# A change to a kernel

A Trainium2 kernel in raw Bass. Each change is traced through the code before it is run; then its result is given, and at the end why.

## The inputs

From the reference program:

~~~python
D_MODEL = 1024
BATCH = 1
SEQ = 512
DEPTH = 1
HEAD_DIM = 128
HEADS_PER_GROUP = 4
ATTN_GROUPS = ((128, 1), (512, 4), (2048, 16))
N_ATTN_GROUPS = len(ATTN_GROUPS)
ATTN_HEADS = HEADS_PER_GROUP * N_ATTN_GROUPS
ATTN_QK_WIDTH = ATTN_HEADS * HEAD_DIM
ATTN_OUT_WIDTH = HEADS_PER_GROUP * HEAD_DIM
BLOCK = 128
ROPE_THETA = 500000.0
ROPE_DIM = HEAD_DIM // 4
SSM_WIDTH = 512
SSM_GROUP = 16
SSM_GROUPS = SSM_WIDTH // SSM_GROUP
SSM_STATE = 64
DT_MIN = 0.001
DT_MAX = 0.1
D_FF = -(-8 * D_MODEL // (3 * 256)) * 256
PLE_DIM = 256
EPS = 1e-6
IN_WIDTH = 3 * ATTN_QK_WIDTH + SSM_WIDTH + 2 * D_MODEL
D_RNN = 1280
RNN_BLOCK = 64
N_RNN_BLOCKS = D_RNN // RNN_BLOCK
CONV_WIDTH = 4
LRU_C = 8.0
N_HEADS_MLA = 16
QK_NOPE = 64
QK_ROPE = 32
V_HEAD = 64
Q_LORA = 384
KV_LORA = 256
ROPE_THETA_2 = 10000.0
Q_BLOCK = 128
D_FF_2 = 2816
FFN_CONV = 3
D_IN = D_RNN + Q_LORA + KV_LORA + QK_ROPE + 2 * D_MODEL
_drawn_inputs = setup_inputs
def setup_inputs(seed=0):
    out = dict(first_inputs(seed))
    for name, value in second_inputs(seed + 1).items():
        if name != "x":
            out[name + "_2"] = value
    return out
def setup_inputs(seed=0):
    import zlib
    import numpy as np
    out = dict(_drawn_inputs(seed))
    spreads = {}
    factors = {'g_mix': 4.196,
     'a_re': 64.0,
     'a_im': 3.316,
     'log_dt': 3.399,
     'b_re': 4.681,
     'b_im': 4.644,
     'c_re': 4.599,
     'c_im': 4.662,
     'b_ada_2': 3.9,
     'norm1_g_2': 8.0,
     'conv_b_2': 7.179,
     'b_gate_a_2': 64.0,
     'b_gate_x_2': 59.294,
     'q_norm_g_2': 8.0,
     'w_uq_2': 2.888,
     'kv_norm_g_2': 8.0,
     'norm2_g_2': 8.0,
     'ffn_conv_b_2': 34.467,
     'final_g_2': 7.57}
    for name, (base, spread) in spreads.items():
        noise = np.random.default_rng([zlib.crc32(name.encode()), seed]).standard_normal(out[name].shape)
        drawn = base * np.exp(spread * noise) if base else spread * noise
        out[name] = __import__('jax').numpy.asarray(drawn.astype(out[name].dtype))
    for name, factor in factors.items():
        out[name] = (out[name] * factor).astype(out[name].dtype)
    return out
~~~

## The kernel

This version passes the check below. Parts that the changes do not touch are left out, as marked.

~~~python
import math
from contextlib import ExitStack
import numpy as np
import concourse.bass as bass
from concourse import mybir
F32 = mybir.dt.float32
F32R = mybir.dt.float32r
BF16 = mybir.dt.bfloat16
I32 = mybir.dt.int32
ALU = mybir.AluOpType
ACT = mybir.ActivationFunctionType
AX = mybir.AxisListType.X
ADD, SUB, MUL, MAX, MIN = ALU.add, ALU.subtract, ALU.mult, ALU.max, ALU.min
T = 512
CB = 8
W = CB * 128
# ... lines 17 to 25 left out
SMALL = [("g_mix", 8), ("g_ffn", 8), ("g_final", 8), ("n1", 8), ("n2", 8), ("gf2", 8), ("b_ada", 48),
         ("convw", 40), ("convb", 10), ("ba", 10), ("bx", 10), ("lru", 10), ("qg", 3), ("kg", 2),
         ("fcw", 132), ("fcb", 44), ("dskip", 4), ("are", 16), ("aim", 16), ("ldt", 16),
# ... lines 29 to 34 left out
NSMALL = _o
HALF, S_N1, S_N2, S_GF = 94, 32, 40, 48
ST_M, ST_D, ST_1, ST_2, ST_R1, ST_R12, ST_V2, ST_K, ST_Q, ST_N3, ST_F, ST_SP, ST_MM, ST_MD = (
# ... lines 38 to 44 stand in the diff
        "angles": "ang ang1 ang2 rel wts lru_a mod pow bpad masks",
        "residual": "h_out h_fd h_pg h_o2 h_dn x2 fin",
        "gated": "ap ga_ev mg fu_ev pr_ev mg2_ev mg2 ua",
# ... lines 48 to 54 stand in the diff
class Counts:
    def __init__(self, nc, ctx):
        self.nc, self.ctx = nc, ctx
# ... lines 58 to 63 left out
    def sig(self, kind, *key, by=1):
        name = SHARED.get(kind, kind)
        n = self.total.get(name, 0) + by
        self.total[name] = n
        if (kind,) + key in self.value:
            raise ValueError(f"{kind} {key} twice")
        self.value[(kind,) + key] = n
        return self.sem(kind), by
    def at(self, kind, *key):
        if self.known is None:
            return self.sem(kind), 1
        return self.sem(kind), self.known[(kind,) + key]
    def start(self):
        self.known, self.value, self.total = self.value, {}, {}
class Dry:
    def op(self, *a, **k):
        return self
    then_inc = wait_ge = matmul = transpose = activation = tensor_tensor = tensor_scalar = op
# ... lines 82 to 87 stand in the diff
YJ = range(22, 26)
Y_OP = [(26 + j, 22 + j) for j in range(4)]
LOW, HIGH, BB, CCP, PP, BL, CP, TT, BT, U4 = 30, 31, 32, 33, 34, (35, 36), 37, 40, (41, 42), 43
ER, EI, RW, DEC, BREP = 44, 45, 46, 47, (75, 76)
GR, GI, W1, W2, W3, H1, H2, Y4 = 48, 49, 50, 26, 27, 28, 29, 27
QT, KT, VT, VN, PT_, PR = (51, 54), (52, 55), (53, 56), (57, 58), (61, 62), (59, 60)
# ... lines 94 to 112 left out
QL, KL = [(49, 50), (30, 31), (72, 73)], [(32, 33), (47, 48)]
# ... lines 114 to 131 left out
def program(nc, blocks, wst, xT, pT, small, consts, pos1, pos2, cT, wadaT, bcmp, ccmp, gblk, spare, spare2, us, ys, out):
    ctx = ExitStack()
    with ctx:
# ... lines 135 to 141 left out
        ones = sb("ones", [128, 128])
# ... lines 143 to 155 left out
        B = [ctx.enter_context(nc.psum_tensor(f"bank{i}", [128, 512], F32))[:, :] for i in range(8)]
        counts = Counts(nc, ctx)
        sig, at = counts.sig, counts.at
        def now(kind):
            return counts.sem(kind), counts.total[kind]
        def F(i, n=1):
            return tf[i] if n == 1 else wide[i]
        def R(i):
            return tr[i]
        def col(name, i=0, n=1):
            return sm[:, SOFF[name] + i:SOFF[name] + i + n]
        def half(ap, c):
            return ap[:, 256 * c:256 * c + 256].rearrange("p (i c) -> p i c", i=16)
        first, done = {}, {}
        def made(name, m):
            return at("blk", done[name, m])
# ... lines 172 to 181 left out
        def tensor(e):
            count = [0]
            def blk(name, k, m, bank, hi, lo, start, stop):
                n = count[0]
                count[0] += 1
                c = n // CB
                if n % CB == 0:
# ... lines 189 to 192 left out
                o = c % NHL * W + n % CB * 128
                e.matmul(bank, whi[:, o:o + 128], hi, start=start, stop=False)
                e.matmul(bank, whi[:, o:o + 128], lo, start=False, stop=False)
                e.matmul(bank, wlo[:, o:o + 128], hi, start=False, stop=stop).then_inc(*sig("blk", n))
            def proj(name, m, bank, ops, ks=None, k0=0, need=None):
                for k in range(len(ops)) if ks is None else ks:
                    if need:
                        e.wait_ge(*at("oplo", need, k))
                    hi, lo = ops[k]
                    blk(name, k0 + k, m, bank, R(hi), R(lo), k == 0, k == len(ops) - 1)
            def proj2(a, ma, ba, b, mb, bb, ops, need, k0=0):
                for k in range(len(ops)):
# ... lines 205 to 211 stand in the diff
                ins.then_inc(*sig("tot", name))
            def spread(name, dg, bank):
                e.wait_ge(*at("dg", name))
                e.matmul(bank, ones[:, :], F(dg), start=True, stop=True).then_inc(*sig("rb", name))
            def turn(bank, tile, n, kind, *key):
                for c in range(n):
# ... lines 218 to 232 stand in the diff
                return at("gate", s - 36)
            def score(b, part):
                h, g = b // 3, b % 3
                q, k = F(QT[b % 2]), F(KT[b % 2])
                bank = B[2 + part]
                if part == 0:
# ... lines 239 to 245 left out
                if g == 0:
                    parts = [[(0, 0, 128, m_diag), (1, 128, 256, m_prev)], [(2, 0, 256, m_prev), (3, 256, 256, m_prev)]][part]
# ... lines 248 to 253 left out
                ins.then_inc(*sig("sc", b, part))
            def values(b):
                g = b % 3
                e.wait_ge(*at("pt1" if g == 0 else "pt0", b))
                vn, p0, p1 = F(VN[b % 2]), F(PT_[0]), F(PT_[1])
# ... lines 259 to 269 left out
            def ssm_turn(j):
                e.wait_ge(*at("bl", j))
                if j:
                    e.wait_ge(*at("ssm_t", j - 1))
                for c in range(2):
                    turn(B[5 + c], BL[c], 4, "bTp", j, c)
            def ssm_direct(j):
                e.wait_ge(*at("cp", j))
                e.wait_ge(*at("brep", j, 1))
                if j:
                    e.wait_ge(*at("y4", j - 1))
# ... lines 281 to 286 left out
            def ssm_b(j):
                e.wait_ge(*at("bT", j, 1))
# ... lines 289 to 294 left out
            def ssm_c(j):
                e.wait_ge(*at("T", j, 3))
# ... lines 297 to 303 left out
            def rows(kind, g):
                bank = B[2 + g]
                if kind:
                    e.wait_ge(*at("rows_sb", 0, g))
# ... lines 308 to 323 left out
            for a in range(17):
# ... lines 325 to 327 left out
                if not 0 <= j < 4:
                    phase = None
# ... lines 330 to 336 stand in the diff
                    if att and part == 1 and b % 3 == 0:
                        score(b, 1)
                    if att and part == 2 and b % 3 == 0:
                        e.wait_ge(*at("p", b, 1))
                        turn(B[3], PR[1], 4, "ptr1", b)
                    proj("in", m, B[s % 2], N1, range(4, 8))
                    if part == 0:
                        if att:
                            e.wait_ge(*at("v_sb", b))
# ... lines 346 to 348 left out
                    if part == 1 and phase == 0:
                        ssm_turn(j)
                    if part == 1 and phase == 1:
                        ssm_direct(j)
                    if part == 1 and att:
                        e.wait_ge(*at("vn", b))
                        e.wait_ge(*at("p", b, 0))
                        turn(B[4], PR[0], 3 if b % 3 == 0 else 4, "ptr0", b)
                    if part == 2:
# ... lines 358 to 363 left out
                    if a == 13 and part < 2:
# ... lines 365 to 392 left out
            for hf in range(2):
# ... lines 394 to 400 left out
                for k in range(11):
                    if k == 0:
                        ba, bb = bank("h_fd", hf, 0), bank("h_fd", hf, 1)
                    e.wait_ge(*at("oplo", "fa", 11 * hf + k))
# ... lines 405 to 444 left out
            for hf in range(2):
                bs = [bank("uv_a" if j % 2 else "uv_v", hf, j) for j in range(4)]
                for k in range(2):
# ... lines 448 to 455 left out
                    if hf == 0:
                        e.wait_ge(*at("oplo", "kl", k))
                    hi, lo = KL[k]
                    for j in range(4):
# ... lines 460 to 463 left out
                        e.matmul(bs[j], R(hi)[:, js], wlo[:, o:o + 512], start=False, stop=k == 1).then_inc(*sig("blk", n + j))
# ... lines 465 to 469 left out
            def up_q(h, ks):
                if ks[0] == 0:
                    if h == 0:
                        e.wait_ge(*at("pr_ev", 4))
                        for k in range(3):
                            e.wait_ge(*at("oplo", "ql", k))
# ... lines 476 to 485 left out
            def fill(n):
                for f in range(fills[0], fills[0] + n):
                    if f % 8 == 0 and f < 64:
                        if f:
                            e.wait_ge(*at("gmla", f // 8 - 1))
# ... lines 491 to 523 left out
            def mtimes(h, kb):
# ... lines 525 to 527 left out
                if kb == 0 and h % 2 == 0 and h:
                    e.wait_ge(*at("oplo", "ym", h // 2 - 1))
                if h == 0 and kb == 0:
                    e.wait_ge(*at("uv_v", 1, 2))
                    e.wait_ge(*at("uv_a", 1, 3))
# ... lines 533 to 554 left out
            def first_pm():
# ... lines 556 to 560 left out
                if f % 2 == 0:
                    e.wait_ge(*at("oplo", "ym", f // 2))
# ... lines 563 to 628 left out
            for hf in range(2):
                for m in range(11 * hf, 11 * hf + 11):
                    ba, bb = bank2(p, "cv_g", m), bank2(p + 1, "cv_u", m)
                    p += 2
                    if m == 0:
                        proj2("up", m, ba, "up", 22 + m, bb, N1, "n3")
                    else:
                        proj("up", m, ba, N1)
                        proj("up", 22 + m, bb, N1)
                ba, bb = bank2(p, "h_dn", hf, 0), bank2(p + 1, "h_dn", hf, 1)
                for k in range(11):
                    e.wait_ge(*at("oplo", "ua", 11 * hf + k))
                    proj("dn", (hf, 0), ba, ACTS2, [k], 11 * hf)
                    proj("dn", (hf, 1), bb, ACTS2, [k], 11 * hf)
                for m in range(2, 8):
                    proj("dn", (hf, m), bank2(p + m, "h_dn", hf, m), ACTS2, k0=11 * hf)
# ... lines 645 to 647 left out
        def scalar(e):
            ready = [0]
            def prep(b):
                for c in range(ready[0], min(b // CB + 3, NCHUNK)):
                    e.wait_ge(*at("w%d" % (c % NRAW), c))
                    if c >= NHL:
                        e.wait_ge(*at("blk", CB * (c - NHL + 1) - 1))
                    e.activation(whi[:, c % NHL * W:(c % NHL + 1) * W], raw[:, c % NRAW * W:(c % NRAW + 1) * W],
                                 ACT.Copy).then_inc(*sig("hi", c))
                    ready[0] = c + 1
            def start_of(name, m):
# ... lines 659 to 692 stand in the diff
                if g:
                    parts = [(n, n * 128, 128) for n in range(4)]
                else:
                    parts = [[(0, 0, 128), (1, 128, 256)], [(2, 0, 256), (3, 256, 256)]][part]
                e.wait_ge(*at("neg", b, part))
                for n, o, w in parts:
                    c = ST_D + g * 16 + n * 4 + h
                    ins = e.activation(F(PR[part])[:, o:o + w], B[2 + part][:, o:o + w], ACT.Exp, scale=SCALE,
                                       bias=scl[:, 4 * (b % 2) + n:4 * (b % 2) + n + 1], accum_out=stat[:, c:c + 1])
                ins.then_inc(*sig("p", b, part))
            def gate(j):
                e.wait_ge(*made("in", 40 + j))
                e.activation(F(GATE[j]), B[j % 2], ACT.Copy if j < 7 else ACT.Sigmoid).then_inc(*sig("gate", j))
            def rows(kind, g):
# ... lines 707 to 710 left out
                e.activation(nat(F(ROWS[kind][g])[0:4, :], d), src, ACT.Copy).then_inc(*sig("rows_sb", kind, g))
            def attn_hi(h):
                e.wait_ge(*at("at_sum", h))
                e.activation(R(AT[h][0]), F(O[0][h]), ACT.Copy).then_inc(*sig("ophi", "at", h))
            def ssm_b(j):
                for c in range(2):
                    e.wait_ge(*at("bTp", j, c))
                    e.activation(F(BT[c]), B[5 + c], ACT.Copy).then_inc(*sig("bT", j, c))
# ... lines 719 to 724 left out
            def ssm_direct(j):
                e.wait_ge(*at("direct", j))
                t, b7 = (x.rearrange("p (k c) -> p k c", k=4) for x in (F(TT), B[7]))
                for r in range(4):
                    rs, o = slice(32 * r, 32 * r + 32), 32 * (3 - r)
                    e.activation(t[rs, :, o:128], b7[rs, :, 0:128 - o], ACT.Copy).then_inc(*sig("T", j, r))
            def ssm_y(j):
                e.wait_ge(*at("c", j))
                e.activation(F(Y4), B[7], ACT.Copy).then_inc(*sig("y4", j))
            for a in range(17):
# ... lines 735 to 749 left out
                if 1 <= a <= 12:
                    d = DIL[b % 3]
                    e.wait_ge(*made("in", 24 + b % 3 * 4 + b // 3))
                    e.activation(perm(F(VT[b % 2]), d), nat(B[(3 * b + 2) % 2], d), ACT.Copy).then_inc(*sig("v_sb", b))
# ... lines 754 to 757 left out
                if a == 14:
                    for g in range(3):
                        e.wait_ge(*at("rel", g))
                        e.activation(F(ROWS[0][g])[0:4, :], F(ROWS[0][g])[0:4, :], ACT.Exp, scale=SCALE).then_inc(*sig("rex", g))
                if a == 16:
                    attn_hi(2)
                if a < 12:
                    d = DIL[a % 3]
                    start_of("in", 12 + m0)
                    e.wait_ge(*made("in", m0))
                    if a:
                        e.wait_ge(*at("ropek", a - 1))
                    e.activation(F(RN)[0:32, :], B[3 * a % 2][0:32, :], ACT.Copy).then_inc(*sig("qn", a))
                    e.activation(perm(F(QT[a % 2]), d), nat(B[3 * a % 2], d), ACT.Copy).then_inc(*sig("q_sb", a))
# ... lines 772 to 774 left out
                if att:
                    e.wait_ge(*at("vtr", b))
                    e.activation(F(VN[b % 2]), B[4], ACT.Copy).then_inc(*sig("vn", b))
# ... lines 778 to 781 left out
                if a == 15:
                    attn_hi(0)
                    for y in range(4):
                        e.wait_ge(*at("yt", y))
                        e.activation(F(U[y]).rearrange("p (c r) -> p r c", r=4), F(YJ[y]).rearrange("p (r c) -> p r c", r=4),
                                     ACT.Gelu_apprx_tanh).then_inc(*sig("gelu", y))
                    for y in range(4):
                        e.wait_ge(*at("gelu", y))
                        e.activation(R(Y_OP[y][0]), F(U[y]), ACT.Copy).then_inc(*sig("ophi", "y", y))
                if a == 16:
                    attn_hi(3)
                if a < 12:
                    start_of("in", 24 + m0)
                    e.wait_ge(*made("in", 12 + m0))
                    e.activation(F(RN)[32:64, :], B[(3 * a + 1) % 2][0:32, :], ACT.Copy).then_inc(*sig("kn", a))
                    e.activation(perm(F(KT[a % 2]), d), nat(B[(3 * a + 1) % 2], d), ACT.Copy).then_inc(*sig("k_sb", a))
# ... lines 798 to 829 left out
            for m in range(8):
                start_of("gb", m)
                if m:
                    e.wait_ge(*at("mg", m - 1))
                    e.activation(R(N1[m - 1][0]), F(GATE[m - 1]), ACT.Copy).then_inc(*sig("ophi", "mg", m - 1))
                start_of("ga", m)
                e.wait_ge(*made("gb", m))
# ... lines 837 to 840 left out
            e.activation(R(N1[7][0]), F(GATE[7]), ACT.Copy).then_inc(*sig("ophi", "mg", 7))
            prep(first.get(("out", 0), 0) + 8)
            for k in range(2):
                e.wait_ge(*at("pT%d" % k))
                e.activation(R(P_OP[k][0]), F(P_RAW[k]), ACT.Copy).then_inc(*sig("ophi", "pl", k))
# ... lines 846 to 1029 left out
            def fill(n):
                f0 = fills[0]
                fills[0] += n
                for m in range(8):
                    if f0 < 8 * m + 8 <= f0 + n:
                        e.wait_ge(*made("in2", 24 + m))
                        e.activation(F(GMLA[m]), B[2], ACT.Copy).then_inc(*sig("gmla", m))
            def ym_hi(j):
                e.wait_ge(*at("mpv", 2 * j + 1, 3))
                e.activation(R(YM[j][0]), B[7], ACT.Copy).then_inc(*sig("ophi", "ym", j))
# ... lines 1040 to 1075 left out
            for m in range(8):
                if m >= 2:
                    start_of("pm", m)
                e.wait_ge(*at("gmla", m))
                e.activation(F(GMLA[m]), F(GMLA[m]), ACT.Sigmoid).then_inc(*sig("gmla_s", m))
                if m:
                    e.wait_ge(*at("mg2", m - 1))
                    e.activation(R(NN[m - 1][0]), F(GMLA[m - 1]), ACT.Copy).then_inc(*sig("ophi", "mg2", m - 1))
            prep(first.get(("out2", 0), 0))
            e.wait_ge(*at("mg2", 7))
            e.activation(R(NN[7][0]), F(GMLA[7]), ACT.Copy).then_inc(*sig("ophi", "mg2", 7))
# ... lines 1087 to 1093 left out
            for k in range(8):
                e.wait_ge(*at("w", "n3", k))
                e.activation(R(N1[k][0]), F(CU[k % 3]), ACT.Identity, bias=mod[:, 24 + k:25 + k]).then_inc(*sig("ophi", "n3", k))
            prep(first.get(("up", 0), 0) + 8)
            p = 0
            for hf in range(2):
                for m in range(11 * hf, 11 * hf + 11):
                    if m:
                        start_of("up", m)
                    if m % 11:
                        e.wait_ge(*at("ua", m - 1))
                        e.activation(R(ACTS2[(m - 1) % 11][0]), F(CG[(m - 1) % 3]), ACT.Copy).then_inc(*sig("ophi", "ua", m - 1))
                    e.wait_ge(*made("up", m))
                    if m >= 3:
                        e.wait_ge(*at("oplo", "ua", m - 3))
                    e.activation(F(CG[m % 3]), B[p % 4], ACT.Identity, bias=col("fcb", m), scale=col("fcw", 88 + m)).then_inc(
# ... lines 1110 to 1114 left out
                    e.wait_ge(*made("up", 22 + m))
                    e.activation(F(CU[m % 3]), B[(p + 1) % 4], ACT.Identity, bias=col("fcb", 22 + m),
                                 scale=col("fcw", 110 + m)).then_inc(*sig("cv1", m))
# ... lines 1118 to 1121 left out
                e.activation(R(ACTS2[10][0]), F(CG[m % 3]), ACT.Copy).then_inc(*sig("ophi", "ua", m))
# ... lines 1123 to 1130 left out
        def vector(e):
            ready = [0]
            def prep(b):
                for c in range(ready[0], min(b // CB + 3, NCHUNK)):
                    ready[0] = c + 1
                    if not on_pool(c):
                        h = c % NHL * W
                        e.wait_ge(*at("hi", c))
                        e.tensor_tensor(wlo[:, h:h + W], raw[:, c % NRAW * W:(c % NRAW + 1) * W], whi[:, h:h + W].bitcast(F32),
                                        SUB).then_inc(*sig("lov", c))
            def start_of(name, m):
                prep(first.get((name, m), 0))
            def then(ins):
                ins.then_inc(*sig("dve", counts.total.get("dve", 0)))
                e.wait_ge(*now("dve"))
            def add_up(name, k, acc, tmp):
                e.wait_ge(*at("sq", name, k))
                if k > 1:
                    e.wait_ge(*at("acc", name, k - 1))
                e.tensor_tensor(F(acc), F(acc), F(tmp[k % 2]), ADD).then_inc(*sig("acc", name, k))
# ... lines 1151 to 1157 left out
            def low(name, k, src, hi, lo):
                e.wait_ge(*at("ophi", name, k))
                e.tensor_tensor(R(lo), src, R(hi).bitcast(F32), SUB).then_inc(*sig("oplo", name, k))
            def scaled(name, n, src, g, rb, w, ops):
                e.wait_ge(*at("rb", name))
                for k in range(n + 1):
                    if 3 <= k < n:
                        e.wait_ge(*at("oplo", name, k - 3))
                    if k < n:
                        e.scalar_tensor_tensor(out=F(w[k % len(w)]), in0=F(src[k]), scalar=g(k), in1=rb, op0=MUL,
# ... lines 1168 to 1173 stand in the diff
                        e.wait_ge(*at("oplo", name, k - 3))
                    if k < 8:
                        e.scalar_tensor_tensor(out=F(w[k % 3]), in0=F(HS[k]), scalar=scl[:, so + k:so + k + 1], in1=rb, op0=MUL,
                                               op1=MUL).then_inc(*sig("w", name, k))
                    if k:
                        hi, lo = ops[k - 1]
                        e.wait_ge(*at("ophi", name, k - 1))
                        e.scalar_tensor_tensor(out=R(lo), in0=F(w[(k - 1) % 3]), scalar=mod[:, sh + k - 1:sh + k],
                                               in1=R(hi).bitcast(F32), op0=ADD, op1=SUB).then_inc(*sig("oplo", name, k - 1))
            def sincos(kind, src, tmp):
                then(e.tensor_scalar(tmp, src, 1.0 / (2 * math.pi), MAGIC, MUL, ADD))
                then(e.tensor_scalar(tmp, tmp, MAGIC, None, SUB))
                for c in (TWO_PI_1, TWO_PI_2, TWO_PI_3):
                    then(e.scalar_tensor_tensor(out=src, in0=tmp, scalar=-c, in1=src, op0=MUL, op1=ADD))
                e.tensor_scalar(src, src, PI_IN, -PI_IN, MIN, MAX).then_inc(*sig(kind, 0))
                e.wait_ge(*at(kind, 0))
                then(e.tensor_scalar(tmp, src, HALF_PI, 2 * math.pi, ALU.is_gt, MUL))
                then(e.scalar_tensor_tensor(out=tmp, in0=src, scalar=HALF_PI, in1=tmp, op0=ADD, op1=SUB))
                e.tensor_scalar(tmp, tmp, PI_IN, -PI_IN, MIN, MAX).then_inc(*sig(kind, 1))
            e.memset(ones[:, :], 1.0).then_inc(*sig("ones"))
            e.memset(scl[:, HALF:HALF + 1], -0.5).then_inc(*sig("half"))
            pv = [F(PP)[:, 16 * i:16 * i + 16] for i in range(32)]
# ... lines 1196 to 1218 stand in the diff
            for c in (1.0 / 24, 1.0 / 6, 0.5, 1.0):
                then(e.tensor_tensor(e_, e_, x_, MUL))
                then(e.tensor_scalar(e_, e_, c, None, ADD))
            then(e.tensor_tensor(e_, e_, x_, MUL))
            for _ in range(8):
                then(e.scalar_tensor_tensor(out=e_, in0=e_, scalar=2.0, in1=e_, op0=ADD, op1=MUL))
            then(e.tensor_scalar(mag, e_, 1.0, None, ADD))
# ... lines 1226 to 1232 stand in the diff
            e.tensor_tensor(bim, mag, sn, MUL)
            e.tensor_tensor(den, are, are, MUL)
            then(e.tensor_tensor(u1, aim, aim, MUL))
            e.tensor_scalar(nr, bre, 1.0, None, SUB)
# ... lines 1237 to 1239 left out
            e.tensor_tensor(u1, bim, aim, MUL)
            e.tensor_tensor(zim, bim, are, MUL)
            then(e.tensor_tensor(u2, nr, aim, MUL))
            e.tensor_tensor(zre, zre, u1, ADD)
# ... lines 1244 to 1250 stand in the diff
            e.wait_ge(*at("bcmp"))
            b_re, b_im = half(F(45), 0), half(F(45), 1)
            q_re, q_im, w_re, w_im = half(F(46), 0), half(F(46), 1), half(F(47), 0), half(F(47), 1)
# ... lines 1254 to 1260 left out
            e.tensor_tensor(bb[0], q_re, w_re, SUB)
            e.tensor_tensor(bb[1], q_im, w_im, ADD)
            (lr_, li_) = lam
# ... lines 1264 to 1267 left out
            for n in (2, 3, 4):
# ... lines 1269 to 1272 left out
                e.tensor_tensor(lr_[:, n, :], u1, u2, SUB)
                then(e.tensor_tensor(li_[:, n, :], nxt_r, nxt_i, ADD))
            then(e.tensor_tensor(mag4, mag, mag, MUL))
# ... lines 1276 to 1282 stand in the diff
                e.wait_ge(*at("k_sb", a))
                if a:
# ... lines 1285 to 1292 left out
            def top(b, part):
                h, g = b // 3, b % 3
                bank = B[2 + part]
                e.wait_ge(*at("sc", b, part))
                if g:
                    then(e.tensor_reduce(stat[:, ST_M + g * 16 + h:ST_M + g * 16 + 16:4], bank.rearrange("p (n c) -> p n c", n=4),
                                         AX, MAX))
                    n0, n1 = 0, 4
                else:
                    n0, n1 = 2 * part, 2 * part + 2
                    for n, o, w in ([(0, 0, 128), (1, 128, 256)], [(2, 0, 256), (3, 256, 256)])[part]:
# ... lines 1304 to 1307 left out
                e.tensor_scalar(scl[:, 4 * (b % 2) + n0:4 * (b % 2) + n1], stat[:, c + 4 * n0:c + 4 * n1 - 3:4], -SCALE, None,
                                MUL).then_inc(*sig("neg", b, part))
            def ssm_in(j, part):
# ... lines 1311 to 1317 left out
                else:
                    e.tensor_tensor(F(GI), B[6], F(ER), MUL)
                    e.tensor_tensor(F(W2), B[5], F(EI), MUL).then_inc(*sig("ssm_t", j))
                    e.wait_ge(*at("ssm_t", j))
                    e.tensor_tensor(F(GR), F(GR), F(W1), ADD)
                    then(e.tensor_tensor(F(GI), F(GI), F(W2), SUB))
            def ssm_scan(j):
                e.tensor_tensor_scan(F(W1), F(DEC), F(GR), 0.0, MUL, ADD)
                e.tensor_tensor_scan(F(W2), F(DEC), F(GI), 0.0, MUL, ADD).then_inc(*sig("scan", j))
            def ssm_y(j):
                e.wait_ge(*at("yj%d" % j, 3))
                e.scalar_tensor_tensor(out=F(YJ[j]), in0=F(U[j]), scalar=col("dskip", j), in1=F(YJ[j]), op0=MUL, op1=ADD).then_inc(
                    *sig("yt", j))
            def relative():
                m0, m1, m2 = (F(s)[0:4, :] for s in ROWS[0])
                mx = F(MX)[0:4, :]
                e.wait_ge(*at("rows_sb", 1, 2))
                then(e.tensor_tensor(mx, m0, m1, MAX))
                then(e.tensor_tensor(mx, mx, m2, MAX))
                for g in range(3):
                    s = F(ROWS[0][g])[0:4, :]
                    e.tensor_tensor(s, s, mx, SUB).then_inc(*sig("rel", g))
# ... lines 1340 to 1415 left out
            for m in range(8):
# ... lines 1417 to 1419 left out
                e.wait_ge(*made("ap", m))
                e.tensor_tensor(F(GATE[m]), F(GATE[m]), B[m % 4], MUL).then_inc(*sig("ap", m))
            for m in range(8):
# ... lines 1423 to 1428 left out
                e.wait_ge(*made("ga", m))
# ... lines 1430 to 1437 left out
            for m in range(8):
# ... lines 1439 to 1441 left out
                e.wait_ge(*made("out", m))
# ... lines 1443 to 1490 left out
                e.scalar_tensor_tensor(out=scl[:, S_N1:S_N1 + 8], in0=mod[:, 8:16], scalar=1.0, in1=col("n1", 0, 8), op0=ADD, op1=MUL)
# ... lines 1492 to 1655 left out
            for m in range(8):
# ... lines 1657 to 1659 left out
                e.wait_ge(*made("pr", m))
# ... lines 1661 to 1723 left out
            for m in range(8):
# ... lines 1725 to 1728 left out
                e.wait_ge(*made("pm", m))
# ... lines 1730 to 1738 left out
            for m in range(8):
# ... lines 1740 to 1742 left out
                e.wait_ge(*made("out2", m))
# ... lines 1744 to 1760 left out
            for hf in range(2):
# ... lines 1762 to 1780 left out
                for m in range(8):
                    if m >= 2:
                        start_of("dn", (hf, m))
                    e.wait_ge(*made("dn", (hf, m)))
# ... lines 1785 to 1793 left out
            for k in range(8):
                e.scalar_tensor_tensor(out=F(HS[k]), in0=F(HS[k]), scalar=col("gf2", k), in1=B[7], op0=MUL, op1=MUL).then_inc(
                    *sig("fin", k))
        def gpsimd(e):
            ready = [0]
            def prep(b):
                for c in range(ready[0], min(b // CB + 3, NCHUNK)):
                    ready[0] = c + 1
                    if on_pool(c):
                        h = c % NHL * W
                        e.wait_ge(*at("hi", c))
                        e.tensor_tensor(wlo[:, h:h + W], raw[:, c % NRAW * W:(c % NRAW + 1) * W], whi[:, h:h + W].bitcast(F32),
                                        SUB).then_inc(*sig("log", c))
            def start_of(name, m):
                prep(first.get((name, m), 0))
# ... lines 1809 to 1812 left out
            def then(ins):
                ins.then_inc(*sig("pool", counts.total.get("pool", 0)))
                e.wait_ge(*now("pool"))
            for t in BL:
                e.memset(F(t), 0.0)
# ... lines 1818 to 1823 stand in the diff
            hr, hi_ = (F(HIGH)[:, 128 * c:128 * c + 128].rearrange("p (i t) -> p i t", i=16) for c in range(2))
            sn, cs, cur_r, cur_i, mag4, u1, u2, nxt = (F(PP)[:, 16 * i:16 * i + 16] for i in (5, 6, 16, 17, 20, 21, 22, 23))
            wa, wb = F(48)[:, 0:256], F(48)[:, 256:512]
            def square():
                e.tensor_tensor(u1, cur_r, cur_r, MUL)
                e.tensor_tensor(u2, cur_i, cur_i, MUL)
                then(e.tensor_tensor(nxt, cur_r, cur_i, MUL))
                e.tensor_tensor(cur_r, u1, u2, SUB)
                then(e.tensor_tensor(cur_i, nxt, nxt, ADD))
            def powers(R_, I_, bits):
                e.memset(R_[:, :, 0:1], 1.0)
                then(e.memset(I_[:, :, 0:1], 0.0))
                for b in range(bits):
# ... lines 1837 to 1843 left out
                    then(e.tensor_tensor(R_[:, :, n:2 * n], w1, w2, SUB))
# ... lines 1845 to 1847 left out
                    square()
            e.wait_ge(*at("sin", 0))
# ... lines 1850 to 1856 left out
            lam = [F(HIGH)[:, 256 + 80 * c:336 + 80 * c].rearrange("p (n i) -> p n i", n=5) for c in range(2)]
# ... lines 1858 to 1877 left out
            def ssm_bl(j):
                dst = [F(x).rearrange("p (k n c) -> p k n c", k=4, n=4) for x in BL]
                if j == 0:
                    e.wait_ge(*at("lam"))
                    e.wait_ge(*at("bz"))
                else:
                    e.wait_ge(*at("bTp", j - 1, 1))
                    e.wait_ge(*at("brep", j - 1, 1))
# ... lines 1886 to 1903 left out
            def ssm_out(j):
# ... lines 1905 to 1910 left out
                else:
                    e.wait_ge(*at("y4", j - 1))
                    e.wait_ge(*at("ysd", j - 1))
                e.wait_ge(*at("scan", j))
# ... lines 1915 to 1980 left out
            prep(CB * NCHUNK)
            root("fin", ST_F)
        def sync(e):
            ready = [0]
            def chunks(n):
                for c in range(ready[0], min(n, NCHUNK)):
                    ready[0] = c + 1
                    if c >= NRAW:
                        e.wait_ge(*lo_at(c - NRAW))
                    e.dma_start(raw[:, c % NRAW * W:(c % NRAW + 1) * W], wst[c]).then_inc(*sig("w%d" % (c % NRAW), c, by=16))
            def until(name, m):
                chunks(chunk_at(name, m) + 6)
# ... lines 1993 to 2004 stand in the diff
                e.wait_ge(*at("us%d" % j))
                if j:
# ... lines 2007 to 2010 left out
                        *sig("u4", j, r, by=16))
            until("in", 0)
            for j in range(4):
                e.wait_ge(*at("u", j))
                e.dma_start(us[j], F(U[j])).then_inc(*sig("us%d" % j, by=16))
            load_u(0)
            for j in range(4):
                until("in", (3 * j + 5) % 3 * 4 + (3 * j + 5) // 3 if j < 3 else 46)
                e.wait_ge(*at("y4", j))
                e.dma_start(ys[j], F(Y4)).then_inc(*sig("ysd", j, by=16))
# ... lines 2021 to 2027 left out
            until("in", 47)
            e.wait_ge(*at("rel", 0))
            e.dma_start(F(SELP)[0:4, :], consts[0:4, 640:1152]).then_inc(*sig("selp", by=16))
            until("ap", 7)
# ... lines 2032 to 2035 left out
            until("pp", 0)
            e.wait_ge(*made("ga", 7))
            e.dma_start(F(POS2).bitcast(I32), pos2[:, :]).then_inc(*sig("pos2", by=16))
            until("pp", 7)
# ... lines 2040 to 2053 left out
            e.wait_ge(*made("fd", (1, 7)))
# ... lines 2055 to 2079 left out
            for k in range(8):
                e.wait_ge(*at("fin", k))
                e.dma_start(out[k], F(HS[k])).then_inc(*sig("io%d" % k, 1, by=16))
            for k in range(8):
                e.wait_ge(*at("io%d" % k, 1))
        dry = Dry()
        for engine in (tensor, scalar, vector, gpsimd, sync):
            engine(dry)
        counts.start()
        with nc.Block() as block:
            @block.tensor
            def _(e):
                tensor(e)
            @block.scalar
            def _(e):
                scalar(e)
            @block.vector
            def _(e):
                vector(e)
            @block.gpsimd
            def _(e):
                gpsimd(e)
            @block.sync
            def _(e):
# ... lines 2104 to 2107 left out
def lay_out(x):
# ... lines 2109 to 2112 left out
    parts = dict(
        g_mix=columns(x["g_mix"], 8), g_ffn=columns(x["g_ffn"], 8), g_final=columns(x["g_final"], 8),
        n1=columns(x["norm1_g_2"], 8), n2=columns(x["norm2_g_2"], 8), gf2=columns(x["final_g_2"], 8),
# ... lines 2116 to 2196 left out
~~~

## The check

Each version is built for the chip and then run in the instruction-level simulator with its race detector on. The run must end, and the outputs must be finite and agree with the reference within bounds. A version can fail by a data race, a semaphore race, a deadlock, NaN or inf, wrong values, a read of memory that it has not written, or a refusal by the build. The simulator fills memory that was never written with NaN and refuses most reads of bytes that still belong to an earlier tile.

## Change 1, to the kernel above

~~~diff
--- before.py
+++ after.py
@@ -38,7 +38,7 @@
     0, 48, 96, 100, 104, 108, 112, 116, 120, 124, 128, 132, 202, 218)
 SHARED = {}
 for _sem, _kinds in {
-        "copied": "u bT ple lat grnn uv_a gmla rows_sb vn T y4 brep qn q_sb kn k_sb v_sb",
+        "copied": "rb_sb bT ple lat grnn uv_a gmla rows_sb vn T y4 brep qn q_sb kn k_sb v_sb",
         "sigmoids": "gate gsig gb_s pg_s lru_r lru_i grnn_s gmla_s",
         "tables": "dt sin cos lru_z cr gelu rex",
         "lru_act": "lru_t lru_e lru_q",
@@ -48,7 +48,7 @@
         "lru_dve": "lru_m lru_b lru_h conv krsh kr_set",
         "ssm_pool": "rot bz bl cp state pow", "lru_pool": "lru_ix lru_x",
         "roped": "ropes ropeq ropek",
-        "ssm_dve": "ssm_t scan yt lam",
+        "ssm_dve": "ssm_t scan yt lam u",
         "turned": "bTp vtr ptr0 ptr1 rows"}.items():
     for _kind in _kinds.split():
         SHARED[_kind] = _sem
@@ -82,6 +82,7 @@
     scalar_tensor_tensor = tensor_copy = memset = tensor_reduce = tensor_tensor_reduce = op
     tensor_tensor_scan = stream_shuffle = reciprocal = dma_start = op
 X_RAW = range(51, 59)
+XG, RBS = [(22, 23), (24, 25), (26, 27), (28, 29), (67, 68), (69, 70), (71, 72), (73, 74)], 66
 N1 = [(2 * k, 2 * k + 1) for k in range(8)]
 U = range(16, 20)
 RC1, RS1 = 20, 21
@@ -205,7 +206,7 @@
                     proj(a, ma, ba, ops, [k], k0, need)
                     proj(b, mb, bb, ops, [k], k0)
             def total(name, acc, bank, last=7):
-                e.wait_ge(*at("acc", name, last))
+                e.wait_ge(*(at("acc_n1", 7) if name == "n1" else at("acc", name, last)))
                 for j in range(4):
                     ins = e.matmul(bank[:, j:j + 1], F(acc)[:, j * 128:(j + 1) * 128], ones[:, 0:1], start=True, stop=True,
                                    skip_group_check=True)
@@ -218,15 +219,15 @@
                     ins = e.transpose(bank[:, c * 128:(c + 1) * 128], F(tile)[:, c * 128:(c + 1) * 128], ident[:, :])
                 ins.then_inc(*sig(kind, *key))
             e.wait_ge(*at("ones"))
+            for _ in range(14):
+                e.matmul(B[7][:, 0:128], ones[:, :], ones[:, :], start=True, stop=True)
+            for k in range(8):
+                e.wait_ge(*at("oplo", "xg", k))
+                for j in range(4):
+                    proj("in", 36 + j, B[2 + j], XG, [k])
             total("n1", 59, B[6])
             spread("n1", 60, B[7])
-            proj2("in", 36, B[0], "in", 37, B[1], N1, "n1")
-            for j in (2, 3):
-                e.wait_ge(*at("u", j - 2))
-                proj("in", 36 + j, B[j - 2], N1)
             def free_a(s):
-                if s < 0:
-                    return at("u", 4 + s)
                 a, part = s // 3, s % 3
                 if a < 12:
                     return at(("q_sb", "k_sb", "v_sb")[part], a)
@@ -330,7 +331,13 @@
                 for part in range(3):
                     s = 3 * a + part
                     m = part * 12 + a % 3 * 4 + a // 3 if a < 12 else 40 + s - 36
+                    if a == 0 and part < 2:
+                        if part == 0:
+                            proj2("in", 0, B[0], "in", 12, B[1], N1, "n1")
+                        continue
                     e.wait_ge(*free_a(s - 2))
+                    if a == 1 and part == 0:
+                        e.wait_ge(*at("u", 3))
                     proj("in", m, B[s % 2], N1, range(4))
                     if att and part == 0:
                         score(b, 0)
@@ -659,34 +666,36 @@
                 prep(first.get((name, m), 0))
             def square(name, k, src, acc, tmp, scale=1.0):
                 if k > 2:
-                    e.wait_ge(*at("acc", name, k - 2))
+                    e.wait_ge(*(at("acc_n1", k - 2) if name == "n1" else at("acc", name, k - 2)))
                 e.activation(F(acc if k == 0 else tmp[k % 2]), src, ACT.Square, scale=scale).then_inc(*sig("sq", name, k))
             e.wait_ge(*at("small"))
             e.activation(F(PP)[:, 0:16], col("ldt", 0, 16), ACT.Exp).then_inc(*sig("dt"))
-            for k in range(8):
-                e.wait_ge(*at("io%d" % k, 0))
-                square("n1", k, F(X_RAW[k]), 59, (60, 61))
+            for k in range(9):
+                if k < 8:
+                    e.wait_ge(*at("io%d" % k, 0))
+                    e.activation(R(XG[k][0]), F(X_RAW[k]), ACT.Copy, scale=col("g_mix", k)).then_inc(*sig("ophi", "xg", k))
+                if k in (0, 2, 4):
+                    prep(4 * k - 2 * CB)
+                if k:
+                    square("n1", k - 1, F(X_RAW[k - 1]), 59, (60, 61))
             e.wait_ge(*at("ang", 0))
             e.activation(F(PP)[:, 80:96], F(PP)[:, 48:64], ACT.Sin).then_inc(*sig("sin", 0))
             e.wait_ge(*at("ang", 1))
             e.activation(F(PP)[:, 96:112], F(PP)[:, 64:80], ACT.Sin).then_inc(*sig("cos", 0))
-            prep(-CB)
+            prep(CB)
             def halves(name, n, w, ops):
                 for k in range(n):
                     e.wait_ge(*at("w", name, k))
                     e.activation(R(ops[k][0]), F(w[k % len(w)]), ACT.Copy).then_inc(*sig("ophi", name, k))
+                    if name == "n1" and k in (1, 5):
+                        prep((k // 4 + 2) * CB)
             halves("n1", 8, (62, 63, 65), N1)
-            prep(8)
+            e.activation(F(RBS), B[7], ACT.Copy).then_inc(*sig("rb_sb"))
+            prep(4 * CB)
             e.wait_ge(*at("ang1", 0))
             e.activation(F(RS1), F(43), ACT.Sin).then_inc(*sig("sin", 1))
             e.wait_ge(*at("ang1", 1))
             e.activation(F(RC1), F(44), ACT.Sin).then_inc(*sig("cos", 1))
-            for j in range(4):
-                if j >= 2:
-                    start_of("in", 36 + j)
-                e.wait_ge(*made("in", 36 + j))
-                e.activation(F(U[j]).rearrange("p (r c) -> p c r", r=4), B[j % 2].rearrange("p (c r) -> p c r", r=4),
-                             ACT.Copy).then_inc(*sig("u", j))
             def exps(b, part):
                 g = b % 3
                 h = b // 3
@@ -1168,6 +1177,8 @@
                                                op1=MUL).then_inc(*sig("w", name, k))
                     if k:
                         low(name, k - 1, F(w[(k - 1) % len(w)]), *ops[k - 1])
+                    if name == "n1" and k in (2, 6):
+                        prep((k // 4 + 2) * CB)
             def modulated(name, rb, w, ops, so, sh):
                 for k in range(9):
                     if 3 <= k < 8:
@@ -1196,23 +1207,33 @@
             dt, x_, e_, ang, tmp, sn, cs, mag, bre, bim, nr, den, zre, zim, u1, u2, _, _, nxt_r, nxt_i, mag4 = pv[:21]
             lam = [F(HIGH)[:, 256 + 80 * c:336 + 80 * c].rearrange("p (n i) -> p n i", n=5) for c in range(2)]
             are, aim = col("are", 0, 16), col("aim", 0, 16)
-            e.wait_ge(*at("dt"))
-            then(e.tensor_tensor(ang, aim, dt, MUL))
-            sincos("ang", ang, tmp)
-            e.wait_ge(*at("sq", "n1", 0))
-            for k in range(1, 8):
-                add_up("n1", k, 59, (60, 61))
+            for k in range(8):
+                hi, lo = XG[k]
+                e.wait_ge(*at("ophi", "xg", k))
+                e.scalar_tensor_tensor(out=R(lo), in0=F(X_RAW[k]), scalar=col("g_mix", k), in1=R(hi).bitcast(F32), op0=MUL,
+                                       op1=SUB).then_inc(*sig("oplo", "xg", k))
+                if k in (0, 2, 4):
+                    prep(4 * k - 2 * CB)
+                if k == 2:
+                    e.wait_ge(*at("dt"))
+                    then(e.tensor_tensor(ang, aim, dt, MUL))
+                    sincos("ang", ang, tmp)
+            prep(CB)
             variance("n1", B[6], 1024, ST_1)
-            prep(-2 * CB)
             e.wait_ge(*at("ident"))
             diagonal("n1", ST_1, 60)
-            prep(-CB)
             scaled("n1", 8, X_RAW, lambda k: col("g_mix", k), B[7], (62, 63, 65), N1)
+            for j in range(4):
+                e.wait_ge(*made("in", 36 + j))
+                if j == 0:
+                    e.wait_ge(*at("rb_sb"))
+                e.tensor_tensor(F(U[j]).rearrange("p (r c) -> p c r", r=4), B[2 + j].rearrange("p (c r) -> p c r", r=4),
+                                F(RBS).rearrange("p (c r) -> p c r", r=4), MUL).then_inc(*sig("u", j))
+            prep(4 * CB)
             e.wait_ge(*at("pos1"))
             then(e.tensor_copy(F(RS1), F(43).bitcast(I32)))
             then(e.tensor_scalar(F(43), F(RS1), col("if1"), None, MUL))
             sincos("ang1", F(43), F(44))
-            prep(8)
             then(e.tensor_tensor(x_, are, dt, MUL))
             then(e.tensor_scalar(x_, x_, 1.0 / 256, None, MUL))
             then(e.tensor_scalar(e_, x_, 1.0 / 720, 1.0 / 120, MUL, ADD))
@@ -1226,7 +1247,7 @@
             e.wait_ge(*at("cst"))
             e.tensor_copy(identb[:, :], F(64)[:, 0:128])
             e.tensor_copy(maskb[:, :], F(64)[:, 128:512]).then_inc(*sig("masks"))
-            start_of("in", 38)
+            start_of("in", 24)
             e.wait_ge(*at("sin", 0))
             e.wait_ge(*at("cos", 0))
             e.tensor_tensor(bre, mag, cs, MUL)
@@ -1244,7 +1265,7 @@
             then(e.tensor_tensor(zim, zim, u2, SUB))
             e.tensor_tensor(zre, zre, den, MUL)
             then(e.tensor_tensor(zim, zim, den, MUL))
-            start_of("in", 39)
+            prep(first.get(("in", 24), 0) + CB)
             e.wait_ge(*at("sin", 1))
             e.wait_ge(*at("cos", 1))
             then(e.tensor_scalar(F(RS1), F(RS1), col("sg1"), None, MUL))
@@ -1276,7 +1297,6 @@
             e.tensor_tensor(mag4, mag4, mag4, MUL)
             e.wait_ge(*at("ccmp"))
             e.tensor_scalar(F(CCP)[:, 256:512], F(CCP)[:, 256:512], -1.0, None, MUL).then_inc(*sig("lam"))
-            start_of("in", 0)
             def rope(a):
                 d = DIL[a % 3]
                 n, w = F(RN)[0:64, :], F(RW2)[0:64, :]
@@ -1818,6 +1838,11 @@
             e.memset(F(DEC), 0.0)
             e.memset(F(TT), 0.0)
             e.memset(F(CP, 3)[:, 0:1280], 0.0).then_inc(*sig("bz"))
+            for k in range(1, 8):
+                e.wait_ge(*at("sq", "n1", k))
+                if k > 1:
+                    e.wait_ge(*at("acc_n1", k - 1))
+                e.tensor_tensor(F(59), F(59), F(60 + k % 2), ADD).then_inc(*sig("acc_n1", k))
             e.wait_ge(*at("half"))
             root("n1", ST_1)
             lr, li = half(F(LOW), 0), half(F(LOW), 1)
@@ -1993,12 +2018,13 @@
             e.dma_start(sm[:, :], small[:, :]).then_inc(*sig("small", by=16))
             for k in range(8):
                 e.dma_start(F(X_RAW[k]), xT[k]).then_inc(*sig("io%d" % k, 0, by=16))
+                if k in (0, 2, 4):
+                    chunks(k // 2 + 1)
             e.dma_start(ident[:, :], consts[:, 0:128]).then_inc(*sig("ident", by=16))
-            chunks(2)
+            chunks(4)
             e.dma_start(F(43).bitcast(I32), pos1[:, :]).then_inc(*sig("pos1", by=16))
-            chunks(3)
+            chunks(5)
             e.dma_start(F(64), consts[:, 0:512]).then_inc(*sig("cst", by=16))
-            chunks(4)
             e.dma_start(F(45), bcmp[:, :]).then_inc(*sig("bcmp", by=16))
             e.dma_start(F(CCP), ccmp[:, :]).then_inc(*sig("ccmp", by=16))
             def load_u(j):
~~~

### Trace

1. Hunks in order.
- SHARED: `u` moves from "copied" (scalar) to "ssm_dve" (vector). `rb_sb` joins "copied". `acc_n1` is unmapped, so it is a new semaphore.
- Tiles: XG pairs are 22-29 and 67-74, RBS is 66.
- tensor: 14 warm-up matmuls into B[7], then "in" 36-39 from XG into B[2..5], total and spread later. "in" 0/12 go by `proj2` into B[0]/B[1]; the `u` waits there go, and `u` 3 is awaited at a=1.
- scalar: XG hi copies, squares one step behind, RBS copy of B[7], changed preps; the U copies are removed.
- vector: XG lo, U products, sums of squares removed, preps moved.
- gpsimd: the sum into tile 59.
- sync: chunk loads moved.

2. Block numbering. XG uses n = 0..31, k outer and j inner, so chunk 0 holds k=0,1 and chunk 3 holds k=6,7. `proj2` takes n = 32..47, chunks 4 and 5. "in" 24 starts at 48, chunk 6. The totals are unchanged: 32 + 16. The lines that record `first`, `done` and the weight order are left out.

3. Preps. Scalar: `prep(4 * k - 2 * CB)` at k=0 gives b=-16, -2+3=1, chunk 0. k=2 gives chunk 1, k=4 chunk 2, `prep(CB)` chunk 3. `halves` at k=1 gives chunk 4, at k=5 chunk 5, and `prep(4 * CB)` chunk 6. Vector visits the same chunks: its k=2 of `scaled` follows low 1, which scalar signals just before hi 4. Could chunk 3 stall? Scalar first waits for "ang", which vector makes at k=2 from "dt", an early signal. With NHL=3, `blk` 7 is awaited, which needs only XG 0,1 and chunk 0. No cycle appears. `on_pool` and the pool's early preps are left out.

4. Sum of squares. Square k, from k=1 on, writes 60+k%2 and for k>2 waits for `acc_n1` k-2, which read that tile. Pool k=1 waits for `sq` 1 and adds tile 61; k=7 waits for `acc_n1` 6 and `sq` 7. `total` waits for `acc_n1` 7. `diagonal` writes 60 only after that total. Each pool step waits for its predecessor.

5. Banks. Does scalar's RBS read of B[7] meet vector's reads in `scaled`? `halves` k=7 waits for `w` 7, the last read of B[7] there. That is ordered. Banks 2-5 are read by vector after `made("in", 36 + j)`; scores into B[2] and `ssm_turn` into B[5] come after `e.wait_ge(*at("u", 3))`. B[0], B[1] have no earlier reader. The `continue` at a=0 skips the rest of parts 0 and 1; `b` would be -1, and the `y4` schedule `(3*j+5)` places the first SSM phase later than a=0, though its defining line is left out.

6. U arithmetic. hi is x·g_mix rounded, lo is x·g_mix - hi, and the product is multiplied by RBS in the same (c r) view. The one PSUM input is legal. X_RAW tile 51 is overwritten by `q_sb` 0 after `made("in", 0)`, which follows every `oplo` n1. The values agree with the old ones.

7. The removed scalar U copies: which orders went with them? Before, scalar's `u` j was signalled after
`e.activation(F(RS1), F(43), ACT.Sin)` and `e.activation(F(RC1), F(44), ACT.Sin)`. So any waiter on `u` knew that the position work in tile 43 was finished. Now vector signals `u` 0..3 first, and only then runs
`then(e.tensor_copy(F(RS1), F(43).bitcast(I32)))`, `tensor_scalar(F(43), F(RS1), ...)` and `sincos("ang1", F(43), F(44))`; scalar's Sin of F(43) is later still.

8. Who else touches tile 43? The tuple `LOW, HIGH, BB, CCP, PP, BL, CP, TT, BT, U4 = 30, 31, 32, 33, 34, (35, 36), 37, 40, (41, 42), 43` gives U4 = 43. Sync runs `e.wait_ge(*at("u", j))`, `dma_start(us[j], F(U[j]))`, then `load_u(0)`, which waits for `us0` and issues four DMAs with `sig("u4", j, r, by=16)`. The extra wait is under `if j:`, so it does not act at j=0. The destination line is left out, but the tile name and signal point to U4.

9. Does another wait close it? `until("in", 0)` runs `chunks(4 + 6)`, up to chunk 9, which waits for lo(9-NRAW). Vector's lo 6 is at `prep(4 * CB)`, just before the pos1 copy; lo 7 comes at `start_of("in", 24)`, after it. Only NRAW of 2 or less would place the load after the ang1 work, and loading six chunks ahead speaks for more. NRAW itself is left out. The `ident`, `cst` and `bcmp` loads carry no wait on ang1. `us0` depends on `u` 0 alone.

10. Timing. After `u` 3, sync needs one store completion (about 2 µs) and then the load. Vector has chunk 6's subtraction if it is its own, a copy, a scale and roughly nine dependent 512-column steps, then scalar the Sin. The load can land inside this sequence. Even if it landed later, nothing orders the DMA write of tile 43 with vector's reads and writes or with scalar's read.

11. Remaining: RBS (66) and XG (67-74) may be reused by hidden names. Scalar's later writes come after its `ang1` wait, hence after all U products, and after PE finished XG. `ssm_y` on vector reads U after a DMA chain that began with `u`. These close.

12. Ranking. The unordered write of tile 43 by `load_u(0)` against the ang1 computation is the first fault, and does not need a special schedule. A deadlock through `on_pool` is only possible. The forecast is a data race. The residual doubt is a left-out wait in `load_u` or a small NRAW.

Verdict before the run: it fails with a data race (chance of passing: 14 in 100).

### Result

The version failed with a data race.

~~~text
RaceCondition: Single-core race (core 0)
WRITE(tile43) without proper synchronization with prior op READ(tile43) which is DVE instruction #50, but this WRITE is only synchronized with DVE instructions through #48. The current op is SDMA packets on HWDGE queue of SP (qSPDynamicHW) engines 0,1,2,3,4,5,6,7,8,9,10,11,12,13,14,15 (#28 on engine 0).
Prior Instruction I-11550 : DVE TensorCopy wait:S[s_pos1]>=16 out=[dt.float32@tile21_set:[[512, 128], [1, 512]]] in=[dt.int32@tile43_set:[[512, 128], [1, 512]]]  update:S[s_dve]++1
Current Instruction I-15094 :  SP DMACopy wait:S[s_us0]>=16 out=[dt.float32@tile43_set:[[512, 32], [128, 4], [1, 128]]] in=[dt.float32@us_set+384:[[512, 32], [16384, 4], [1, 128]]] queue=qSPDynamicHW mode=Copy oob_is_err=True cce_op=AluOpType.bypass single_packet=False ant_dge_precooked=True  update:S[s_u4]+=16
~~~

## Trying a fix

Step 8 names it: `load_u(0)`, DMA I-15094, writes tile 43 after waiting `us0`. Its DVE knowledge ends at #48, before TensorCopy #50, the pos1 read step 7 moved behind `u`. The repair can await `cos` 1, which follows every vector read and scalar's Sin of tile 43.

~~~diff
--- before.py
+++ after.py
@@ -2040,4 +2040,5 @@
                 e.wait_ge(*at("u", j))
                 e.dma_start(us[j], F(U[j])).then_inc(*sig("us%d" % j, by=16))
+            e.wait_ge(*at("cos", 1))
             load_u(0)
             for j in range(4):
~~~

Scalar signals `cos` 1 after its Sin of tile 43 and after `ang1` 1, which closes vector's use of the tile. Sync has by then issued pos1 and chunks through 9, while `cos` 1 needs only chunk 6, so no wait cycle is visible. The remaining risk is another hidden order once carried by scalar's `u`, perhaps for tile 44, also named ER, whose writer is left out. Chance of passing: 77 in 100.

The patched version passed the check.

The patched version passed, though it was not run on a chip. `cos` 1 follows `sin` 1 and `ang1` 1, so the patch cures the fault. It asks slightly more than tile 43 needs: the `Sin` of `F(44)` must finish too. The `us` stores stay early. The chunk range and the tile 44 doubt rest on left-out lines.

## Why change 1 failed

The deciding rule, from the message and the code, is that a DMA which reloads a reused tile must be ordered after every earlier read and write of its bytes. Before the change, scalar's `u` came after both `ang1` waits and both `Sin` steps, so `us0` carried that order. A chip would be harmed (not run): the Trainium skill's overview page calls unsynchronised access to one memory a real hazard, so position angles could be computed from `us` data.

The trace in hindsight. The forecast of a data race was right. Steps 7 and 8 decided it, and both hold.

Step 3 took NHL as 3, a guess; step 5 used a left-out definition of `b`. Step 8 inferred the destination of the DMA from a left-out line, and the message confirms it. Step 9 left NRAW open; the message settles that the chunk waits did not order the write behind the copy. Step 10's roughly nine dependent steps in `sincos` recount correctly, but its store completion after `u` 3 is not always needed: the store behind `us0` waits only for `u` 0 and may be complete by then. The doubt about a deadlock through `on_pool` was not settled by the failing run, which stopped at the race; the patched version keeps those preps and ended.

To carry over. When a signal moves to another engine or earlier in a program, list every waiter on it and check which other tiles' reads and writes it had been ordering, above all where a DMA reloads a reused tile.
